# A change to a kernel

A Trainium2 kernel in Tile for eight cores. Each change is traced through the code before it is run; then its result is given, and at the end why.

## The inputs

From the reference program:

~~~python
D_MODEL = 1024
BATCH = 1
SEQ = 512
DEPTH = 1
N_MEM = 256
RMS_EPS = 1e-6
GN_EPS = 1e-5
ATT_HEADS = 8
ATT_HEAD_DIM = 64
ATT_WIDTH = ATT_HEADS * ATT_HEAD_DIM
ROT_DIM = ATT_HEAD_DIM // 4
ROPE_THETA = 500000.0
DILATED_PATTERNS = ((128, 1), (512, 4), (2048, 16))
RET_HEADS = 4
RET_HEAD_DIM = 128
RET_WIDTH = RET_HEADS * RET_HEAD_DIM
RET_CHUNK = 128
RET_ROPE_THETA = 10000.0
MIX_WIDTH = ATT_WIDTH + RET_WIDTH
IN_PROJ_WIDTH = 3 * ATT_WIDTH + 4 * RET_WIDTH
XATT_HEADS = 4
XATT_HEAD_DIM = D_MODEL // XATT_HEADS
FFN_HIDDEN = -(-(8 * D_MODEL) // (3 * 256)) * 256
kernel_name = "hymba_dilated_retention_hybrid_layer"
_drawn_inputs = setup_float32
def setup_float32(seed: int = 0) -> dict:
    key = jax.random.key(0)
    ks = jax.random.split(key, 20)
    def w(k, shape, fan_in):
        return jax.random.normal(k, shape, jnp.float32) * (fan_in ** -0.5)
    def gain(k, n):
        return 1.0 + 0.05 * jax.random.normal(k, (DEPTH, n), jnp.float32)
    return {
        "x": jax.random.normal(ks[0], (BATCH, SEQ, D_MODEL), jnp.float32),
        "mem": jax.random.normal(ks[1], (BATCH, N_MEM, D_MODEL), jnp.float32),
        "pre_mix_g": gain(ks[2], D_MODEL),
        "post_mix_g": gain(ks[3], D_MODEL),
        "w_in": w(ks[4], (DEPTH, D_MODEL, IN_PROJ_WIDTH), D_MODEL),
        "attn_gn_g": gain(ks[5], ATT_WIDTH),
        "ret_gn_g": gain(ks[6], RET_WIDTH),
        "w_out": w(ks[7], (DEPTH, MIX_WIDTH, D_MODEL), MIX_WIDTH),
        "pre_mem_g": gain(ks[8], D_MODEL),
        "post_mem_g": gain(ks[9], D_MODEL),
        "mem_norm_g": gain(ks[10], D_MODEL),
        "w_q_mem": w(ks[11], (DEPTH, D_MODEL, D_MODEL), D_MODEL),
        "w_kv_mem": w(ks[12], (DEPTH, D_MODEL, 2 * D_MODEL), D_MODEL),
        "w_o_mem": w(ks[13], (DEPTH, D_MODEL, D_MODEL), D_MODEL),
        "pre_ffn_g": gain(ks[14], D_MODEL),
        "post_ffn_g": gain(ks[15], D_MODEL),
        "w_gate_up": w(ks[16], (DEPTH, D_MODEL, 2 * FFN_HIDDEN), D_MODEL),
        "w_down": w(ks[17], (DEPTH, FFN_HIDDEN, D_MODEL), FFN_HIDDEN),
    }
def setup_float32(seed=0):
    import zlib
    import numpy as np
    out = dict(_drawn_inputs(seed))
    spreads = {}
    factors = {'ret_gn_g': 2.731}
    for name, (base, spread) in spreads.items():
        noise = np.random.default_rng([zlib.crc32(name.encode()), seed]).standard_normal(out[name].shape)
        drawn = base * np.exp(spread * noise) if base else spread * noise
        out[name] = __import__('jax').numpy.asarray(drawn.astype(out[name].dtype))
    for name, factor in factors.items():
        out[name] = (out[name] * factor).astype(out[name].dtype)
    return out
def setup_inputs():
    return {k: jnp.asarray(v).astype(jnp.bfloat16) for k, v in setup_float32(0).items()}
~~~

## The kernel

This version passes the check below.

~~~python
import math
import ml_dtypes
import numpy as np
import concourse.bass as bass
from concourse import mybir
from concourse.libnrt import PhysicalAddress
from concourse.replica_groups import get_dma_mask_from_physical, logical_to_physical_core_id
F32 = mybir.dt.float32
BF = mybir.dt.bfloat16
AF = mybir.ActivationFunctionType
OP = mybir.AluOpType
AX = mybir.AxisListType
GROUPS = [list(range(8))]
def input_shard_spec():
    return {"w_down": (None, ("core_a", "core_b", "hbm"), None)}
def _tables():
    p = np.arange(128)
    pos = (np.arange(4)[None, :] * 128 + p[:, None]).astype(np.float64)
    ident = np.eye(128)
    causal = (p[None, :] >= p[:, None]).astype(np.float64)
    inv = 10000.0 ** (-(np.arange(0, 128, 2) / 128.0))
    ang = pos[:, :, None] * inv
    cosr = np.cos(ang).reshape(128, 256)
    sinr = np.sin(ang).reshape(128, 256)
    inva = 500000.0 ** (-(np.arange(0, 16, 2) / 16.0))
    anga = pos[:, :, None] * inva
    ca, sa = np.cos(anga), np.sin(anga)
    acos = np.repeat(np.concatenate([ca, ca], -1)[:, :, None, :], 2, axis=2).reshape(128, 128)
    asin = np.repeat(np.concatenate([-sa, sa], -1)[:, :, None, :], 2, axis=2).reshape(128, 128)
    bfa = np.concatenate([acos, asin], 1).astype(ml_dtypes.bfloat16)
    bfb = np.concatenate([causal, cosr, sinr], 1).astype(ml_dtypes.bfloat16)
    delta = 384 + p[:, None] - np.arange(512)[None, :]
    c = ((delta >= 0) & (delta <= 128)).astype(int) + ((delta >= 0) & (delta % 4 == 0)) + ((delta >= 0) & (delta % 16 == 0))
    amask = np.where(c > 0, 8.0 * np.log(np.maximum(c, 1)), -1e30).astype(np.float32)
    gam = np.zeros((4, 128, 8), np.float32)
    for h in range(4):
        lg = math.log(1.0 - 2.0 ** (-5.0 - h))
        gam[h, :, 0:4] = 4e-5 * np.exp(-2.0 * lg * pos)
        gam[h, :, 4:8] = np.exp(-lg * pos) * 128 ** -0.5
    return ident.astype(ml_dtypes.bfloat16), bfa, bfb, amask, gam
def kernel(tc, ins, outs):
    nc = tc.nc
    out = outs[0]
    V, S, G, T = nc.vector, nc.scalar, nc.gpsimd, nc.tensor
    ident_np, bfa_np, bfb_np, amask_np, gam_np = _tables()
    ident_d = nc.inline_tensor(ident_np, name="c_ident")
    bfa_d = nc.inline_tensor(bfa_np, name="c_bfa")
    bfb_d = nc.inline_tensor(bfb_np, name="c_bfb")
    amask_d = nc.inline_tensor(amask_np, name="c_amask")
    gam_d = nc.inline_tensor(gam_np, name="c_gam")
    dma = nc.sync.dma_start
    pid = nc.sync.partition_id()
    c64 = nc.sync.snap(pid * 64)
    oth64 = nc.sync.snap(((pid // 2) * 2 + 1 - pid % 2) * 64)
    hd = nc.sync.snap(pid // 2)
    c128 = nc.sync.snap(hd * 128)
    h256 = nc.sync.snap(hd * 256)
    c352 = nc.sync.snap(pid * 352)
    ET = mybir.EngineType
    with tc.sbuf_pool(name="sb", bufs=1) as sb, tc.sbuf_pool(name="wk", bufs=2) as wk, tc.psum_pool(name="ps", bufs=1) as ps:
        def B(i, shape, dt=F32):
            return ps.tile(shape, dt, tag=f"b{i}", name=f"b{i}")
        yA = sb.tile([128, 8, 64], BF, name="yA")
        GK = ((0, 4), (1, 5), (2, 6, 3, 7))
        GA = [sb.tile([128, len(ks), 8, 128], BF, name=f"GA{i}") for i, ks in enumerate(GK)]
        VOA = sb.tile([128, 8, 1024], BF, name="VOA")
        hA = [sb.tile([128, 2, 8, 64], BF, name=f"hA{i}") for i in range(4)]
        RA = sb.tile([128, 8, 64], F32, name="RA")
        pA = [sb.tile([128, 8, w], BF, name=f"pA{i}") for i, w in enumerate((256, 128, 128))]
        oA = [sb.tile([128, 8, 256], BF, name=f"oA{i}") for i in range(2)]
        every = [yA, GA[0], VOA, *hA, RA, *pA[0:2], *oA, pA[2], GA[1], GA[2]]
        for t in oA:
            G.memset(t[:], 0.0)
        with tc.collective(replica_groups=GROUPS, shared_outs=[e[:] for e in every], sems=len(every)) as cc, tc.manual_schedule(engines={ET.PE, ET.Pool, ET.Activation, ET.DVE}):
            def send(i, src, **kw):
                inc = cc.remote_dma_broadcast_einops(every[i][:], src, remote_sem=cc.sems[i], **kw)
                cc.wait_inc(cc.sems[i], inc, acquire=[every[i][:]])
            grow = sb.tile([128, 128], BF, name="grow")
            grow2 = sb.tile([128, 128], BF, name="grow2")
            V.memset(grow[:], 0.0)
            V.memset(grow2[:], 0.0)
            nhalf = sb.tile([128, 8], F32, name="nhalf")
            V.memset(nhalf[:], -0.5)
            ones1 = sb.tile([1, 64], BF, name="ones1")
            V.memset(ones1[:], 1.0)
            warm = sb.tile([128, 512], BF, name="warm")
            V.memset(warm[:], 0.0)
            ident = sb.tile([128, 128], BF, name="ident")
            S.dma_start(out=ident[:], in_=ident_d[:, :])
            S.dma_start(out=grow[0:8, :], in_=ins["pre_mix_g"][0, :].rearrange("(k p) -> k p", p=128))
            x_sb = sb.tile([128, 4, 1024], BF, tag="a8", name="x_sb")
            dma(out=x_sb[:, 0, :], in_=ins["x"][0, 0:128, :])
            for t in range(1, 4):
                dma(out=x_sb[:, t, :], in_=ins["x"][0, t * 128:(t + 1) * 128, :])
            win = ins["w_in"][0].rearrange("(k p) (j c) -> p k j c", p=128, c=512)
            watt = sb.tile([128, 8, 192], BF, tag="d3", name="watt")
            for j in range(3):
                dma(out=watt[:, :, j * 64:(j + 1) * 64], in_=win[:, :, j, bass.ds(c64, 64)])
            bfa = sb.tile([128, 256], BF, name="bfa")
            dma(out=bfa[:], in_=bfa_d[:, :])
            acos = bfa[:, 0:128].rearrange("p (t j f) -> p t j f", t=4, j=2)
            asin = bfa[:, 128:256].rearrange("p (t j f) -> p t j f", t=4, j=2)
            wret = sb.tile([128, 8, 448], BF, tag="c7", name="wret")
            def load_wret(kc):
                ks = slice(kc * 4, kc * 4 + 4)
                dma(out=wret[:, ks, 0:128], in_=win[:, ks, 3, bass.ds(c128, 128)])
                dma(out=wret[:, ks, 128:256], in_=win[:, ks, 4, bass.ds(c128, 128)])
                dma(out=wret[:, ks, 256:320], in_=win[:, ks, 5, bass.ds(c64, 64)])
                dma(out=wret[:, ks, 320:384], in_=win[:, ks, 5, bass.ds(oth64, 64)])
                dma(out=wret[:, ks, 384:448], in_=win[:, ks, 6, bass.ds(c64, 64)])
            load_wret(0)
            amask = sb.tile([128, 512], F32, name="amask")
            dma(out=amask[:], in_=amask_d[:, :])
            load_wret(1)
            mem = sb.tile([128, 1024], BF, tag="e2", name="mem")
            dma(out=mem[:], in_=ins["mem"][0, bass.ds((pid % 2) * 128, 128), :])
            gmem = sb.tile([128, 1024], BF, name="gmem")
            dma(out=gmem[:], in_=ins["mem_norm_g"][0:1, :].to_broadcast([128, 1024]))
            bfb = sb.tile([128, 640], BF, name="bfb")
            dma(out=bfb[:], in_=bfb_d[:, :])
            causal = bfb[:, 0:128]
            cosr = bfb[:, 128:384].rearrange("p (t f) -> p t f", t=4)
            sinr = bfb[:, 384:640].rearrange("p (t f) -> p t f", t=4)
            wkv = sb.tile([128, 8, 512], BF, tag="a8", name="wkv")
            wkv_v = ins["w_kv_mem"][0].rearrange("(k p) (j c) -> p k j c", p=128, c=1024)
            def load_wkv(j):
                for kc in range(2):
                    ks = slice(kc * 4, kc * 4 + 4)
                    dma(out=wkv[:, ks, j * 256:(j + 1) * 256], in_=wkv_v[:, ks, j, bass.ds(h256, 256)])
            load_wkv(0)
            wq = sb.tile([128, 8, 256], BF, name="wq")
            wq_v = ins["w_q_mem"][0].rearrange("(k p) c -> p k c", p=128)
            for kc in range(2):
                ks = slice(kc * 4, kc * 4 + 4)
                dma(out=wq[:, ks, :], in_=wq_v[:, ks, bass.ds(h256, 256)])
            gam = sb.tile([128, 8], F32, name="gam")
            dma(out=gam[:], in_=gam_d[bass.ds(hd, 1), :, :].rearrange("o p f -> (o p) f"))
            for i, n in enumerate(["mem_norm_g", "pre_mem_g", "pre_ffn_g"]):
                dma(out=grow2[i * 8:(i + 1) * 8, :], in_=ins[n][0, :].rearrange("(k p) -> k p", p=128))
            dma(out=grow2[24:25, 0:64], in_=ins["attn_gn_g"][:, bass.ds(c64, 64)])
            dma(out=grow2[24:25, 64:128], in_=ins["ret_gn_g"][:, bass.ds(c64, 64)])
            load_wkv(1)
            wo = sb.tile([128, 2, 1024], BF, name="wo")
            wo_v = ins["w_o_mem"][0, bass.ds(h256, 256), :].rearrange("(k p) c -> p k c", p=128)
            for k in range(2):
                dma(out=wo[:, k, :], in_=wo_v[:, k, :])
            xown = sb.tile([128, 512], BF, name="xown")
            for n in range(2):
                dma(out=xown[n * 64:(n + 1) * 64, :], in_=ins["x"][0, bass.ds(c64, 64), n * 512:(n + 1) * 512])
            prow = sb.tile([1, 3, 1024], BF, name="prow")
            for i, nme in enumerate(["post_mix_g", "post_mem_g", "post_ffn_g"]):
                dma(out=prow[:, i, :], in_=ins[nme][0:1, :])
            wout = sb.tile([128, 8, 1024], BF, name="wout")
            for rc_ in range(4):
                for b in range(2):
                    dma(out=wout[b * 64:(b + 1) * 64, rc_ * 2:rc_ * 2 + 2, :], in_=ins["w_out"][0, b * 512 + rc_ * 128:b * 512 + rc_ * 128 + 128, :].rearrange("(r p) c -> p r c", p=64))
            def rsq(ssum, n, eps, name, w=1):
                v = sb.tile([128, w], F32, name=name + "v")
                r = sb.tile([128, w], F32, name=name)
                V.tensor_scalar(v[:], ssum, 1.0 / n, eps, OP.mult, OP.add)
                G.tensor_tensor(r[:], v[:], nhalf[:, 0:w], OP.pow)
                return r, v
            dummy = sb.tile([1, 8], F32, name="dummy")
            V.memset(dummy[:], 1.0)
            epsc = sb.tile([128, 1], F32, name="epsc")
            V.memset(epsc[:], 1e-6)
            def act_set(func):
                S.activation(dummy[:], dummy[:], func)
            def std(ssum, eps, name):
                d = sb.tile([128, 1], F32, name=name)
                S.activation(d[:], ssum, AF.Sqrt, scale=1.0 / 1024, bias=eps)
                return d
            def fill(n, bank):
                wps = B(bank, [128, 512])
                for _ in range(n):
                    T.matmul(wps[:], warm[:, 0:128], warm[:], start=True, stop=True)
            def gk(i, w):
                return gcol[:, i * 8:(i + 1) * 8].unsqueeze(2).to_broadcast([128, 8, w])
            fill(6, 5)
            gcol = sb.tile([128, 40], F32, name="gcol")
            ss1 = sb.tile([128, 4], F32, name="ss1")
            rstd1 = sb.tile([128, 4], F32, name="rstd1")
            xT = sb.tile([128, 8, 512], BF, tag="b8", name="xT")
            attP = [B(i, [128, 2, 256]) for i in range(2)]
            retP = [B(2 + i, [128, 512]) for i in range(3)]
            def att_proj(t):
                for k in range(8):
                    T.matmul(attP[t // 2][:, t % 2, 0:192], xT[:, k, t * 128:(t + 1) * 128], watt[:, k, :], start=(k == 0), stop=(k == 7))
            def ret_proj(t, ks):
                for k in ks:
                    T.matmul(retP[t][:, 0:448], xT[:, k, t * 128:(t + 1) * 128], wret[:, k, :], start=(k == 0), stop=(k == 7))
            c0, c1 = range(4), range(4, 8)
            gps = B(3, [128, 8], BF)
            T.transpose(gps[:], grow[0:8, :], ident[0:8, 0:8])
            V.tensor_copy(gcol[:, 0:8], gps[:])
            for t in range(4):
                junk = wk.tile([128, 1024], BF, tag="junk", name="junk")
                S.activation(junk[:], x_sb[:, t, :], AF.Square, accum_out=ss1[:, t:t + 1])
                if t == 0:
                    for hh in range(2):
                        xp = B(6 + hh, [128, 4, 128], BF)
                        for k in range(4):
                            T.transpose(xp[:, k, :], x_sb[:, 0, (hh * 4 + k) * 128:(hh * 4 + k + 1) * 128], ident[:])
                        V.tensor_tensor(xT[:, hh * 4:hh * 4 + 4, 0:128], xp[:], gcol[:, hh * 4:hh * 4 + 4].unsqueeze(2).to_broadcast([128, 4, 128]), OP.mult)
                else:
                    xp = B((6, 4, 6, 7)[t], [128, 8, 128], BF)
                    for k in range(8):
                        T.transpose(xp[:, k, :], x_sb[:, t, k * 128:(k + 1) * 128], ident[:])
                    V.tensor_tensor(xT[:, :, t * 128:(t + 1) * 128], xp[:], gk(0, 128), OP.mult)
                if t in (1, 2):
                    fill(2, 5)
                sv = wk.tile([128, 1], F32, name="sv")
                G.tensor_scalar(sv[:], ss1[:, t:t + 1], 1.0 / 1024, 1e-6, OP.mult, OP.add)
                G.tensor_tensor(rstd1[:, t:t + 1], sv[:], nhalf[:, 0:1], OP.pow)
            retP.append(B(5, [128, 512]))
            aqkv = sb.tile([128, 4, 192], BF, name="aqkv")
            for tp in range(2):
                for t in (tp * 2, tp * 2 + 1):
                    att_proj(t)
                for t in (tp * 2, tp * 2 + 1):
                    S.activation(aqkv[:, t, :], attP[tp][:, t % 2, 0:192], AF.Copy, scale=rstd1[:, t:t + 1])
            ret_proj(0, c0)
            ret_proj(1, c0)
            qk8 = aqkv[:, :, 0:128].rearrange("p t (j f) -> p t j f", j=2)
            ta = wk.tile([128, 4, 2, 16], F32, name="ta")
            tb = wk.tile([128, 4, 2, 16], F32, name="tb")
            V.tensor_tensor(ta[:], qk8[:, :, :, 0:16], acos, OP.mult)
            V.tensor_tensor(tb[:, :, :, 0:8], qk8[:, :, :, 8:16], asin[:, :, :, 0:8], OP.mult)
            V.tensor_tensor(tb[:, :, :, 8:16], qk8[:, :, :, 0:8], asin[:, :, :, 8:16], OP.mult)
            V.tensor_tensor(qk8[:, :, :, 0:16], ta[:], tb[:], OP.add)
            aTp = B(6, [128, 4, 128], BF)
            for t in range(4):
                T.transpose(aTp[:, t, :], aqkv[:, t, 0:128], ident[:])
            ret_proj(2, c0)
            ret_proj(3, range(2))
            aqT = sb.tile([64, 512], BF, name="aqT")
            akT = sb.tile([64, 512], BF, name="akT")
            V.tensor_copy(aqT[:], aTp[0:64].rearrange("p t f -> p (t f)"))
            S.copy(akT[:], aTp[64:128].rearrange("p t f -> p (t f)"))
            ssm = sb.tile([128, 1], F32, name="ssm")
            memn = sb.tile([128, 1024], BF, tag="f2", name="memn")
            junk = wk.tile([128, 1024], BF, tag="junk", name="junk")
            S.activation(junk[:], mem[:], AF.Square, accum_out=ssm[:])
            G.tensor_tensor(gmem[:], mem[:], gmem[:], OP.mult)
            vm = sb.tile([128, 1], F32, name="vm")
            rstm = sb.tile([128, 1], F32, name="rstm")
            G.tensor_scalar(vm[:], ssm[:], 1.0 / 1024, 1e-6, OP.mult, OP.add)
            G.tensor_tensor(rstm[:], vm[:], nhalf[:, 0:1], OP.pow)
            y_sb = sb.tile([128, 4, 128], BF, name="y_sb")
            amx = sb.tile([128, 4], F32, name="amx")
            anb = sb.tile([128, 4], F32, name="anb")
            al = sb.tile([128, 4], F32, name="al")
            aO = B(7, [128, 4, 64])
            ape, apT = {}, {}
            def att_s(t):
                n = (t + 1) * 128
                asp = B(t % 2, [128, 512])
                T.matmul(asp[:, 0:n], aqT[:, t * 128:(t + 1) * 128], akT[:, 0:n], start=True, stop=True)
                sm = wk.tile([128, 512], F32, tag="sm", name="sm")
                V.tensor_tensor_reduce(sm[:, 0:n], asp[:, 0:n], amask[:, 512 - n:512], 1.0, -3e38, OP.add, OP.max, amx[:, t:t + 1])
                V.tensor_scalar(anb[:, t:t + 1], amx[:, t:t + 1], -0.125, None, OP.mult)
                ape[t] = wk.tile([128, 512], BF, name=f"pe{t % 2}")
                S.activation(ape[t][:, 0:n], sm[:, 0:n], AF.Exp, bias=anb[:, t:t + 1], scale=0.125, accum_out=al[:, t:t + 1])
            def att_t(t0):
                n = 2 * t0 + 3
                pTp = B(6 if t0 == 0 else 1, [128, 7, 128], BF)
                pT = wk.tile([128, 7, 128], BF, name="pT")
                i = 0
                for t in (t0, t0 + 1):
                    for J in range(t + 1):
                        T.transpose(pTp[:, i, :], ape[t][:, J * 128:(J + 1) * 128], ident[:])
                        apT[t, J] = pT[:, i, :]
                        i += 1
                apT[t0] = (pT, pTp, n)
            def att_tc(t0):
                pT, pTp, n = apT[t0]
                (S.copy if t0 else V.tensor_copy)(pT[:, 0:n], pTp[:, 0:n])
            def att_o(t):
                for J in range(t + 1):
                    T.matmul(aO[:, t, :], apT[t, J], aqkv[:, J, 128:192], start=(J == 0), stop=(J == t))
            rsb = sb.tile([128, 4, 448], BF, name="rsb")
            rrot = sb.tile([128, 4, 2, 128], BF, name="rrot")
            rc = [wk.tile([128, 2, 2, 2, 64], BF, name="rc") for _ in range(2)]
            rs = [wk.tile([128, 2, 2, 2, 64], BF, name="rs") for _ in range(2)]
            def ret_ev(t):
                S.activation(rsb[:, t, :], retP[t][:, 0:448], AF.Copy, scale=rstd1[:, t:t + 1])
            def ret_rope(tp):
                t0 = tp * 2
                q4 = rsb[:, t0:t0 + 2, 0:256].rearrange("p t (a f) -> p t a f", a=4)
                cb = cosr[:, t0:t0 + 2, :].unsqueeze(2).to_broadcast([128, 2, 4, 64])
                sbc = sinr[:, t0:t0 + 2, :].unsqueeze(2).to_broadcast([128, 2, 4, 64])
                V.tensor_tensor(rc[tp][:].rearrange("p t j h f -> p t (j h) f"), q4, cb, OP.mult)
                V.tensor_tensor(rs[tp][:].rearrange("p t j h f -> p t (j h) f"), q4, sbc, OP.mult)
                rc4 = rc[tp][:].rearrange("p t j h f -> p (t j) h f")
                rs4 = rs[tp][:].rearrange("p t j h f -> p (t j) h f")
                ro = rrot[:, t0:t0 + 2].rearrange("p t j (h f) -> p (t j) h f", h=2)
                V.tensor_tensor(ro[:, :, 0, :], rc4[:, :, 0, :], rs4[:, :, 1, :], OP.subtract)
                V.tensor_tensor(ro[:, :, 1, :], rc4[:, :, 1, :], rs4[:, :, 0, :], OP.add)
            att_s(0)
            att_s(1)
            ret_proj(3, range(2, 4))
            att_s(2)
            att_s(3)
            ret_proj(0, c1)
            pair = sb.tile([128, 256], F32, name="pair")
            G.tensor_tensor(pair[:, 0:128].rearrange("p (a f) -> p a f", a=2), ident[:, 0:64].unsqueeze(1).to_broadcast([128, 2, 64]), ident[:, 64:128].unsqueeze(1).to_broadcast([128, 2, 64]), OP.add)
            G.tensor_tensor(pair[:, 128:256].rearrange("p (a f) -> p a f", a=4), pair[:, 0:32].unsqueeze(1).to_broadcast([128, 4, 32]), pair[:, 32:64].unsqueeze(1).to_broadcast([128, 4, 32]), OP.add)
            ret_proj(1, c1)
            ret_ev(0)
            att_t(0)
            att_tc(0)
            ret_ev(1)
            ret_proj(2, c1)
            ret_ev(2)
            V.tensor_scalar(memn[:], gmem[:], rstm[:], None, OP.mult)
            ret_rope(0)
            ret_proj(3, c1)
            ret_ev(3)
            rT = [B(2 + j, [128, 4, 128], BF) for j in range(2)]
            def ret_t(tp):
                for t in (tp * 2, tp * 2 + 1):
                    for j in range(2):
                        T.transpose(rT[j][:, t, :], rrot[:, t, j, :], ident[:])
            wqT = sb.tile([128, 2, 1024], BF, name="wqT")
            def wq_t(d, bank):
                wp = B(bank, [128, 8, 128], BF)
                for k in range(8):
                    T.transpose(wp[:, k, :], wq[:, k, d * 128:(d + 1) * 128], ident[:])
                return wp
            def wq_c(wp, d, hh, copy):
                copy(wqT[:, d, hh * 512:(hh + 1) * 512], wp[:, hh * 4:hh * 4 + 4, :].rearrange("p k f -> p (k f)"))
            mTp = B(0, [128, 8, 128], BF)
            for k in range(8):
                T.transpose(mTp[:, k, :], memn[:, k * 128:(k + 1) * 128], ident[:])
            ret_t(0)
            att_t(2)
            ret_rope(1)
            memT = sb.tile([128, 8, 128], BF, name="memT")
            for hh in range(2):
                S.copy(memT[:, hh * 4:hh * 4 + 4, :], mTp[:, hh * 4:hh * 4 + 4, :])
            rqT = sb.tile([128, 512], BF, name="rqT")
            rkT = sb.tile([128, 512], BF, name="rkT")
            S.copy(rqT[:, 0:256], rT[0][:, 0:2].rearrange("p t f -> p (t f)"))
            S.copy(rkT[:, 0:256], rT[1][:, 0:2].rearrange("p t f -> p (t f)"))
            att_o(0)
            att_o(1)
            wp0 = wq_t(0, 6)
            wp1 = wq_t(1, 4)
            wq_c(wp0, 0, 0, V.tensor_copy)
            ret_t(1)
            V.tensor_copy(rqT[:, 256:512], rT[0][:, 2:4].rearrange("p t f -> p (t f)"))
            V.tensor_copy(rkT[:, 256:512], rT[1][:, 2:4].rearrange("p t f -> p (t f)"))
            rth = sb.tile([128, 4, 64], F32, name="rth")
            S.activation(rth[:], rsb[:, :, 384:448], AF.Tanh, scale=0.5)
            att_tc(2)
            rgs = sb.tile([128, 4, 64], F32, name="rgs")
            G.tensor_tensor(rgs[:], rth[:], rsb[:, :, 384:448], OP.mult)
            G.tensor_tensor(rgs[:], rgs[:], rsb[:, :, 384:448], OP.add)
            kvp = B(5, [128, 4, 128])
            kvT = sb.tile([128, 4, 128], BF, name="kvT")
            def kv_mm(d):
                for k in range(8):
                    T.matmul(kvp[:, d, :], wkv[:, k, d * 128:(d + 1) * 128], memT[:, k, :], start=(k == 0), stop=(k == 7))
            kv_mm(0)
            rST = sb.tile([128, 4, 512], BF, name="rST")
            wq_c(wp0, 0, 1, V.tensor_copy)
            for J, bk in enumerate((0, 2, 3, 6)):
                sp = B(bk, [128, 512])
                n = 512 - 128 * J
                T.matmul(sp[:, 0:n], rkT[:, J * 128:(J + 1) * 128], rqT[:, J * 128:512], start=True, stop=True)
                V.scalar_tensor_tensor(rST[:, J, J * 128:(J + 1) * 128], sp[:, 0:128], gam[:, 4 + J:5 + J], causal, OP.mult, OP.mult)
                if J < 3:
                    S.activation(rST[:, J, (J + 1) * 128:512], sp[:, 128:n], AF.Copy, scale=gam[:, 4 + J:5 + J])
            kv_mm(1)
            att_o(2)
            att_o(3)
            asq = wk.tile([128, 4, 64], F32, name="asq")
            S.activation(asq[:], aO[:], AF.Square)
            S.copy(kvT[:, 0:2], kvp[:, 0:2])
            wq_c(wp1, 1, 0, V.tensor_copy)
            wq_c(wp1, 1, 1, S.copy)
            ass = sb.tile([128, 4], F32, name="ass")
            V.tensor_reduce(ass[:], asq[:], AX.X, OP.add)
            al2 = sb.tile([128, 4], F32, name="al2")
            V.scalar_tensor_tensor(al2[:], al[:], 1e-6, al[:], OP.mult, OP.mult)
            av = sb.tile([128, 4], F32, name="av")
            V.scalar_tensor_tensor(av[:], ass[:], 1.0 / 64, al2[:], OP.mult, OP.add)
            ars = sb.tile([128, 4], F32, name="ars")
            G.tensor_tensor(ars[:], av[:], nhalf[:, 0:4], OP.pow)
            rO = [B(b, [128, 2, 128]) for b in (0, 2)]
            rst = sb.tile([128, 4, 6], F32, name="rst")
            rmv = sb.tile([128, 4, 2], F32, name="rmv")
            rve = sb.tile([128, 4], F32, name="rve")
            rrs = sb.tile([128, 4], F32, name="rrs")
            rn = sb.tile([128, 4, 64], F32, name="rn")
            for tp in range(2):
                t0 = tp * 2
                for t in (t0, t0 + 1):
                    for J in range(t + 1):
                        T.matmul(rO[tp][:, t - t0, :], rST[:, J, t * 128:(t + 1) * 128], rsb[:, J, 256:384], start=(J == 0), stop=(J == t))
                for t in (t0, t0 + 1):
                    V.bn_stats(rst[:, t, :], rO[tp][:, t - t0, :])
                for t in (t0, t0 + 1):
                    V.bn_aggr(rmv[:, t, :], rst[:, t, :])
                V.scalar_tensor_tensor(rve[:, t0:t0 + 2], rmv[:, t0:t0 + 2, 1], 4.0, gam[:, t0:t0 + 2], OP.mult, OP.add)
                G.tensor_tensor(rrs[:, t0:t0 + 2], rve[:, t0:t0 + 2], nhalf[:, 0:2], OP.pow)
            Gm_ = sb.tile([128, 8, 128], BF, tag="e2", name="Gm")
            Gm = [Gm_[:, 0:2], Gm_[:, 2:4], Gm_[:, 4:8]]
            gp = [B(b, [128, 4, 128]) for b in (6, 4)]
            for hh, kset in enumerate(((0, 4, 1, 5), (2, 6, 3, 7))):
                for i, kk in enumerate(kset):
                    for d in range(2):
                        T.matmul(gp[hh][:, i, :], wqT[:, d, kk * 128:(kk + 1) * 128], kvT[:, d, :], start=(d == 0), stop=(d == 1))
            S.copy(Gm[0], gp[0][:, 0:2])
            send(1, Gm[0], repeat="R p k m -> S p k R m")
            kv_mm(2)
            kv_mm(3)
            for t in range(4):
                V.scalar_tensor_tensor(rn[:, t, :], rO[t // 2][:, t % 2, 0:64], rmv[:, t, 0:1], rgs[:, t, :], OP.subtract, OP.mult)
            for t in range(4):
                S.activation(y_sb[:, t, 0:64], aO[:, t, :], AF.Copy, scale=ars[:, t:t + 1])
            V.tensor_tensor(y_sb[:, :, 64:128], rn[:], rrs[:].unsqueeze(2).to_broadcast([128, 4, 64]), OP.mult)
            gps2 = B(1, [128, 64], BF)
            T.transpose(gps2[:, 0:25], grow2[0:25, :], ident[0:25, 0:25])
            S.copy(gcol[:, 8:33], gps2[:, 0:25])
            yTp = B(3, [128, 4, 128], BF)
            for t in range(4):
                T.transpose(yTp[:, t, :], y_sb[:, t, :], ident[:])
            yT = sb.tile([128, 512], BF, name="yT")
            V.tensor_scalar(yT[:], yTp[:].rearrange("p t f -> p (t f)"), gcol[:, 32:33], None, OP.mult)
            send(0, yT[:].rearrange("p (s f) -> p s f", s=8), rearrange="R p S f -> S p R f")
            S.copy(kvT[:, 2:4], kvp[:, 2:4])
            S.copy(Gm[1], gp[0][:, 2:4])
            S.copy(Gm[2], gp[1][:])
            for i in (1, 2):
                send(12 + i, Gm[i], repeat="R p k m -> S p k R m")
            VOm = sb.tile([128, 1024], BF, tag="f2", name="VOm")
            for hh in range(2):
                vp = B((1, 6)[hh], [128, 512])
                for d in range(2):
                    T.matmul(vp[:], kvT[:, 2 + d, :], wo[:, d, hh * 512:(hh + 1) * 512], start=(d == 0), stop=(d == 1))
                (V.tensor_copy if hh else S.copy)(VOm[:, hh * 512:(hh + 1) * 512], vp[:])
            send(2, VOm[:], repeat="R p c -> S p R c")
            def square_sum(src, w=256):
                jk = wk.tile([128, w], BF, name=f"jk{w}")
                s1 = wk.tile([128, 1], F32, name="s1")
                S.activation(jk[:], src, AF.Square, accum_out=s1[:])
                return s1
            def pair_sum(parts, bank, pr=0):
                tot = B(bank, [128, 1])
                for i, s1 in enumerate(parts):
                    T.matmul(tot[:], pair[:, pr * 128:(pr + 1) * 128], s1[:], start=(i == 0), stop=(i == len(parts) - 1))
                return tot
            def row_mm(banks, groups, lhs, rhs):
                ya = [B(b, [128, 256]) for b in banks]
                for g in groups:
                    for ch in range(2):
                        for r in g:
                            for n in range(2):
                                T.matmul(ya[ch][n * 64:(n + 1) * 64, :], lhs(r), rhs(r, n * 512 + ch * 256), start=(r == groups[0][0]), stop=(r == groups[-1][-1]))
                return ya
            def post_add(ya, i, res, nm, mid):
                tmp = wk.tile([128, 512], F32, tag="sm", name="ptmp")
                xn = sb.tile([128, 512], BF, name=nm)
                sq = [square_sum(ya[0][:])]
                V.tensor_tensor(tmp[:, 0:256], ya[0][:], gpost[:, i, 0:256], OP.mult)
                sq.append(square_sum(ya[1][:]))
                fill(2, 5)
                tot = pair_sum(sq, 6)
                sd = std(tot[:], epsc[:], nm + "r")
                mid()
                V.tensor_tensor(tmp[:, 256:512], ya[1][:], gpost[:, i, 256:512], OP.mult)
                V.reciprocal(sd[:], sd[:])
                for ch in range(2):
                    V.scalar_tensor_tensor(xn[:, ch * 256:(ch + 1) * 256], tmp[:, ch * 256:(ch + 1) * 256], sd[:], res[:, ch * 256:(ch + 1) * 256], OP.mult, OP.add)
                return xn
            gpost = sb.tile([128, 2, 512], BF, name="gpost")
            gpostq = sb.tile([128, 256], BF, name="gpostq")
            def gain(i, bank):
                gq = B(bank, [128, 512])
                for n in range(2):
                    T.matmul(gq[n * 64:(n + 1) * 64, :], ones1[:], prow[:, i, n * 512:(n + 1) * 512], start=True, stop=True)
                S.copy(gpost[:, i, :], gq[:])
            gain(0, 3)
            act_set(AF.Sqrt)
            ya = row_mm((6, 7), [list(range(8))], lambda r: yA[:, r, :], lambda r, c: wout[:, r, c:c + 256])
            gq4 = B(0, [128, 256])
            def gains():
                gain(1, 3)
                for q in range(4):
                    T.matmul(gq4[q * 32:(q + 1) * 32, :], ones1[:, 0:32], prow[:, 2, q * 256:(q + 1) * 256], start=True, stop=True, tile_position=(0, q * 32))
                fill(3, 5)
            x1 = post_add(ya, 0, xown, "x1", gains)
            wgu = sb.tile([128, 8, 2, 352], BF, name="wgu")
            x1T = sb.tile([128, 4, 2, 64], BF, name="x1T")
            sq = []
            for i in range(2):
                x1Tp = B((4, 1)[i], [128, 2, 2, 64], BF)
                for c in range(2):
                    T.transpose(x1Tp[:, c].rearrange("p n f -> p (n f)"), x1[:, (i * 2 + c) * 128:(i * 2 + c + 1) * 128], ident[:])
                V.tensor_tensor(x1T[:, i * 2:i * 2 + 2], x1Tp[:], gcol[:, 16:24].rearrange("p (n c) -> p c n", c=4)[:, i * 2:i * 2 + 2].unsqueeze(3).to_broadcast([128, 2, 2, 64]), OP.mult)
                sq.append(square_sum(x1[:, i * 256:(i + 1) * 256]))
            V.tensor_copy(wgu[0:1, 0, 0, 0:1], x1[0:1, 0:1])
            V.tensor_copy(wgu[0:1, 4, 0, 0:1], x1[0:1, 0:1])
            wgu_v = ins["w_gate_up"][0].rearrange("(k p) (j c) -> p k j c", p=128, c=2816)
            for kc in range(2):
                ks = slice(kc * 4, kc * 4 + 4)
                for j in range(2):
                    dma(out=wgu[:, ks, j, :], in_=wgu_v[:, ks, j, bass.ds(c352, 352)])
            S.copy(gpostq[:], gq4[:])
            act_set(AF.Exp)
            scp = [B((2, 3)[h], [128, 256]) for h in range(2)]
            def score(h, i):
                for j, k in enumerate(GK[i]):
                    for hp in range(2):
                        T.matmul(scp[h][hp * 64:(hp + 1) * 64], x1T[:, k % 4, k // 4, :], GA[i][:, j, hp * 4 + h * 2:hp * 4 + h * 2 + 2, :].rearrange("p r m -> p (r m)"), start=(i == 0 and j == 0), stop=(i == 2 and j == 3))
            for i in range(2):
                for h in range(2):
                    score(h, i)
            tot = pair_sum(sq, 6)
            score(0, 2)
            score(1, 2)
            r2, _ = rsq(tot[:], 1024, 1e-6, "r2")
            r2s = sb.tile([128, 1], F32, name="r2s")
            V.tensor_scalar(r2s[:], r2[:], 1.0 / 16, None, OP.mult)
            fill(5, 5)
            cmx = sb.tile([128, 2], F32, name="cmx")
            cnb = sb.tile([128, 2], F32, name="cnb")
            cl = sb.tile([128, 2], F32, name="cl")
            crl = sb.tile([128, 2], F32, name="crl")
            cp = sb.tile([128, 2, 256], BF, name="cp")
            cT = sb.tile([128, 4, 2, 64], BF, name="cT")
            for h in range(2):
                V.tensor_reduce(cmx[:, h:h + 1], scp[h][:], AX.X, OP.max)
                V.tensor_scalar(cnb[:, h:h + 1], cmx[:, h:h + 1], r2s[:], -1.0, OP.mult, OP.mult)
                S.activation(cp[:, h, :], scp[h][:], AF.Exp, bias=cnb[:, h:h + 1], scale=r2s[:], accum_out=cl[:, h:h + 1])
            for h in range(2):
                V.reciprocal(crl[:, h:h + 1], cl[:, h:h + 1])
                V.tensor_scalar(cp[:, h, :], cp[:, h, :], crl[:, h:h + 1], None, OP.mult)
                cTp = B((1, 4)[h], [128, 2, 2, 64], BF)
                for b in range(2):
                    T.transpose(cTp[:, b].rearrange("p n f -> p (n f)"), cp[:, h, b * 128:(b + 1) * 128], ident[:])
                (V.tensor_copy if h else S.copy)(cT[:, 2 * h:2 * h + 2], cTp[:])
                if h == 0:
                    act_set(AF.Sqrt)
                    fill(2, 5)
            ya = row_mm((0, 7), [[0, 4, 1, 5], [2, 6, 3, 7]], lambda r: cT[:, r % 4, r // 4, :], lambda r, c: VOA[:, r, c:c + 256])
            x2 = post_add(ya, 1, x1, "x2", lambda: fill(4, 5))
            hT = [sb.tile([128, 2, 64], BF, name=f"hT{i}") for i in range(4)]
            sq = []
            for c in range(4):
                hTp = B((4, 1, 2, 3)[c], [128, 2, 64], BF)
                T.transpose(hTp[:].rearrange("p n f -> p (n f)"), x2[:, c * 128:(c + 1) * 128], ident[:])
                V.tensor_tensor(hT[c][:], hTp[:], gcol[:, 24 + c:32:4].unsqueeze(2).to_broadcast([128, 2, 64]), OP.mult)
                send(3 + c, hT[c][:], repeat="R p n f -> S p n R f")
                if c % 2:
                    sq.append(square_sum(x2[:, (c - 1) * 128:(c + 1) * 128]))
            fill(2, 7)
            tot = pair_sum(sq, 6)
            r3, _ = rsq(tot[:], 1024, 1e-6, "r3")
            fill(1, 7)
            x2q = [sb.tile([128, 256], BF, name=f"x2q{i}") for i in range(2)]
            for hf in range(2):
                for q in range(4):
                    dma(out=x2q[hf][q * 32:(q + 1) * 32, :], in_=x2[(q // 2) * 64 + hf * 32:(q // 2) * 64 + hf * 32 + 32, (q % 2) * 256:(q % 2) * 256 + 256])
            wd = sb.tile([128, 3, 1024], BF, tag="c7", name="wd")
            V.tensor_copy(wd[0:1, 0, 0:1], hT[3][0:1, 0, 0:1])
            V.tensor_copy(wd[0:1, 2, 0:1], hT[3][0:1, 0, 0:1])
            dma(out=wd[:, 0:2, :], in_=ins["w_down"][0, 0:256, :].rearrange("(k p) c -> p k c", p=128))
            dma(out=wd[0:96, 2, :], in_=ins["w_down"][0, 256:352, :])
            RAh = RA[:].rearrange("p r (h f) -> p h r f", h=2)
            hid = sb.tile([128, 3, 2, 8, 32], BF, tag="d3", name="hid")
            gu = [[B(ht * 2 + j, [128, 8, 2, 32]) for j in range(2)] for ht in range(3)]
            def up_mm(cs, ht):
                w = 128 if ht < 2 else 96
                for j in range(2):
                    for c in cs:
                        for n in range(2):
                            T.matmul(gu[ht][j][0:w].rearrange("p r h f -> p (r h f)"), wgu[:, n * 4 + c, j, ht * 128:ht * 128 + w], hA[c][:, n].rearrange("p r f -> p (r f)"), start=(c == 0 and n == 0), stop=(c == 3 and n == 1))
            for ht in range(3):
                up_mm((0,), ht)
            Rp = B(7, [128, 64])
            T.matmul(Rp[:], r3[0:64, :].to_broadcast([64, 128]), pair[0:64, 0:64], start=True, stop=True)
            act_set(AF.Tanh)
            Rm = sb.tile([128, 64], F32, name="Rm")
            V.tensor_copy(Rm[:], Rp[:])
            send(7, Rm[:], repeat="R p f -> S p R f")
            for ht in range(3):
                up_mm((1,), ht)
            for ht in range(3):
                up_mm((2, 3), ht)
                w = 128 if ht < 2 else 96
                gv, uv = [gu[ht][j][0:w].rearrange("p r h f -> p h r f") for j in range(2)]
                parts = [(0, 2)] if ht < 2 else [(0, 1), (1, 2)]
                gt = wk.tile([128, 2, 8, 32], F32, tag="junk", name="gt")
                th = wk.tile([128, 2, 8, 32], F32, tag="sm", name="th")
                gw = wk.tile([128, 2, 8, 32], F32, name="gw")
                for a, b in parts:
                    V.tensor_tensor(gt[0:w, a:b], gv[:, a:b], RAh[0:w, a:b], OP.mult)
                    S.activation(th[0:w, a:b], gt[0:w, a:b], AF.Tanh, scale=0.5)
                for a, b in parts:
                    V.tensor_tensor(gw[0:w, a:b], gt[0:w, a:b], uv[:, a:b], OP.mult)
                    V.scalar_tensor_tensor(hid[0:w, ht, a:b], th[0:w, a:b], 1.0, gw[0:w, a:b], OP.add, OP.mult)
            part_ = sb.tile([128, 2, 8, 256], BF, tag="b8", name="part")
            part = [part_[:, i] for i in range(2)]
            dps = [[B(b, [128, 2, 256]) for b in (6, 7, 0, 1)], None]
            def down_mm(hf, sp_, s2, hts):
                for ht in hts:
                    w = 128 if ht < 2 else 96
                    for q in range(4):
                        T.matmul(dps[hf][sp_][q * 32:(q + 1) * 32, s2, :], hid[0:w, ht, hf, sp_ * 2 + s2, :], wd[0:w, ht, q * 256:(q + 1) * 256], start=(ht == 0), stop=(ht == 2), tile_position=(0, q * 32))
            for sp_ in range(4):
                down_mm(0, sp_, 0, (0, 1))
            def stats():
                tot = B(2, [128, 2])
                eps4 = sb.tile([128, 2], F32, name="eps4")
                for hf in range(2):
                    s1 = square_sum(x2q[hf][:], 256)
                    T.matmul(tot[:, hf:hf + 1], pair[:, 128:256], s1[:], start=True, stop=True)
                act_set(AF.Sqrt)
                V.tensor_scalar(eps4[:], tot[:], 4e-6 / 1024, 4e-12, OP.mult, OP.add)
                return eps4
            for hf in range(2):
                if hf:
                    dps[1] = [B(b, [128, 2, 256]) for b in (3, 2, 4, 5)]
                for sp_ in range(4):
                    down_mm(hf, sp_, 0, (0, 1, 2) if hf else (2,))
                    down_mm(hf, sp_, 1, (0, 1, 2))
                    if hf == 0 and sp_ == 0:
                        eps4 = stats()
                    pc = S.copy if sp_ % 2 == hf else V.tensor_copy
                    pc(part[hf][:, sp_ * 2:sp_ * 2 + 2, :], dps[hf][sp_][:])
                if hf == 0:
                    send(8, part[0], rearrange="R p S f -> S p R f")
                else:
                    for ch in range(2):
                        send((9, 12)[ch], part[1][:, :, ch * 128:ch * 128 + 128], rearrange="R p S f -> S p R f")
            for hf in range(2):
                w = 256 >> hf
                y4 = [B(6 + hf - ch, [128, w]) for ch in range(hf + 1)]
                src = [pA[0]] if hf == 0 else pA[1:]
                s1 = []
                for ch in range(hf + 1):
                    for r in range(8):
                        T.matmul(y4[ch][:], ident[:], src[ch][:, r, :], start=(r == 0), stop=(r == 7))
                    s1.append(square_sum(y4[ch][:], w))
                if hf == 0:
                    fill(2, 2)
                tot = pair_sum(s1, hf, 1)
                if hf == 0:
                    fill(3, 2)
                sd = std(tot[:], eps4[:, hf:hf + 1], f"r4{hf}")
                tmp = wk.tile([128, 256], F32, tag="sm", name="tmp4")
                for ch in range(hf + 1):
                    V.tensor_tensor(tmp[:, ch * w:ch * w + w], y4[ch][:], gpostq[:, ch * w:ch * w + w], OP.mult)
                V.reciprocal(sd[:], sd[:])
                x3 = sb.tile([128, 256], BF, name=f"x3{hf}")
                V.scalar_tensor_tensor(x3[:], tmp[:], sd[:], x2q[hf][:], OP.mult, OP.add)
                for arm in tc.SwitchCoreId([ET.Pool]):
                    rank = arm.logical % 8
                    chip = [logical_to_physical_core_id(arm.logical - rank + q, arm.node_id_4) for q in range(8)]
                    dst = PhysicalAddress.from_phys(chip[0], node_id=arm.node_id_4)
                    mask = [get_dma_mask_from_physical(q, chip[0]) for q in chip]
                    cc.remote_dma(oA[hf][:, rank, :], x3[:], remote_sem=cc.sems[10 + hf], pid=dst.pnc, routing_id=dst.rid, dma_engine_mask=mask[rank])
                    if rank == 0:
                        cc.wait_inc(cc.sems[10 + hf], sum(bin(m).count("1") for m in mask), acquire=[oA[hf][:]])
                for q in range(4):
                    dma(out=out[0, :, q * 256:(q + 1) * 256].rearrange("(r h p) f -> h p r f", h=2, p=32)[hf], in_=oA[hf][q * 32:(q + 1) * 32, :, :])
~~~

## The check

Each version is built for the chip and then run in the instruction-level simulator with its race detector on. The run must end, and the outputs must be finite and agree with the reference within bounds. A version can fail by a data race, a semaphore race, a deadlock, NaN or inf, wrong values, a read of memory that it has not written, or a refusal by the build. The simulator fills memory that was never written with NaN and refuses most reads of bytes that still belong to an earlier tile. Tile gives a tile its slot at its first write; tiles of one tag take their slots in the order in which the code first writes them, while other ready work may be reordered; a deadlock over slots is found when the kernel is built.

## Change 1, to the kernel above

~~~diff
--- before.py
+++ after.py
@@ -61,7 +61,7 @@
         def B(i, shape, dt=F32):
             return ps.tile(shape, dt, tag=f"b{i}", name=f"b{i}")
         yA = sb.tile([128, 8, 64], BF, name="yA")
-        GK = ((0, 4), (1, 5), (2, 6, 3, 7))
+        GK = ((0,), (4, 1, 5), (2, 6, 3, 7))
         GA = [sb.tile([128, len(ks), 8, 128], BF, name=f"GA{i}") for i, ks in enumerate(GK)]
         VOA = sb.tile([128, 8, 1024], BF, name="VOA")
         hA = [sb.tile([128, 2, 8, 64], BF, name=f"hA{i}") for i in range(4)]
@@ -121,6 +121,8 @@
             causal = bfb[:, 0:128]
             cosr = bfb[:, 128:384].rearrange("p (t f) -> p t f", t=4)
             sinr = bfb[:, 384:640].rearrange("p (t f) -> p t f", t=4)
+            gam = sb.tile([128, 8], F32, name="gam")
+            dma(out=gam[:], in_=gam_d[bass.ds(hd, 1), :, :].rearrange("o p f -> (o p) f"))
             wkv = sb.tile([128, 8, 512], BF, tag="a8", name="wkv")
             wkv_v = ins["w_kv_mem"][0].rearrange("(k p) (j c) -> p k j c", p=128, c=1024)
             def load_wkv(j):
@@ -133,27 +135,27 @@
             for kc in range(2):
                 ks = slice(kc * 4, kc * 4 + 4)
                 dma(out=wq[:, ks, :], in_=wq_v[:, ks, bass.ds(h256, 256)])
-            gam = sb.tile([128, 8], F32, name="gam")
-            dma(out=gam[:], in_=gam_d[bass.ds(hd, 1), :, :].rearrange("o p f -> (o p) f"))
-            for i, n in enumerate(["mem_norm_g", "pre_mem_g", "pre_ffn_g"]):
-                dma(out=grow2[i * 8:(i + 1) * 8, :], in_=ins[n][0, :].rearrange("(k p) -> k p", p=128))
-            dma(out=grow2[24:25, 0:64], in_=ins["attn_gn_g"][:, bass.ds(c64, 64)])
-            dma(out=grow2[24:25, 64:128], in_=ins["ret_gn_g"][:, bass.ds(c64, 64)])
             load_wkv(1)
             wo = sb.tile([128, 2, 1024], BF, name="wo")
             wo_v = ins["w_o_mem"][0, bass.ds(h256, 256), :].rearrange("(k p) c -> p k c", p=128)
             for k in range(2):
                 dma(out=wo[:, k, :], in_=wo_v[:, k, :])
+            wout = sb.tile([128, 8, 1024], BF, name="wout")
             xown = sb.tile([128, 512], BF, name="xown")
+            prow = sb.tile([1, 3, 1024], BF, name="prow")
+            tiny = [(grow2[i * 8:(i + 1) * 8, :], ins[n][0, :].rearrange("(k p) -> k p", p=128)) for i, n in enumerate(["mem_norm_g", "pre_mem_g", "pre_ffn_g"])]
+            tiny.append((grow2[24:25, 0:64], ins["attn_gn_g"][:, bass.ds(c64, 64)]))
+            tiny.append((grow2[24:25, 64:128], ins["ret_gn_g"][:, bass.ds(c64, 64)]))
+            for i, n in enumerate(["post_mix_g", "post_mem_g", "post_ffn_g"]):
+                tiny.append((prow[:, i, :], ins[n][0:1, :]))
             for n in range(2):
-                dma(out=xown[n * 64:(n + 1) * 64, :], in_=ins["x"][0, bass.ds(c64, 64), n * 512:(n + 1) * 512])
-            prow = sb.tile([1, 3, 1024], BF, name="prow")
-            for i, nme in enumerate(["post_mix_g", "post_mem_g", "post_ffn_g"]):
-                dma(out=prow[:, i, :], in_=ins[nme][0:1, :])
-            wout = sb.tile([128, 8, 1024], BF, name="wout")
+                tiny.append((xown[n * 64:(n + 1) * 64, :], ins["x"][0, bass.ds(c64, 64), n * 512:(n + 1) * 512]))
             for rc_ in range(4):
                 for b in range(2):
                     dma(out=wout[b * 64:(b + 1) * 64, rc_ * 2:rc_ * 2 + 2, :], in_=ins["w_out"][0, b * 512 + rc_ * 128:b * 512 + rc_ * 128 + 128, :].rearrange("(r p) c -> p r c", p=64))
+                    for o, i_ in tiny[:2] if rc_ < 1 else tiny[:1]:
+                        dma(out=o, in_=i_)
+                    tiny = tiny[2:] if rc_ < 1 else tiny[1:]
             def rsq(ssum, n, eps, name, w=1):
                 v = sb.tile([128, w], F32, name=name + "v")
                 r = sb.tile([128, w], F32, name=name)
@@ -345,9 +347,8 @@
             att_o(0)
             att_o(1)
             wp0 = wq_t(0, 6)
+            ret_t(1)
             wp1 = wq_t(1, 4)
-            wq_c(wp0, 0, 0, V.tensor_copy)
-            ret_t(1)
             V.tensor_copy(rqT[:, 256:512], rT[0][:, 2:4].rearrange("p t f -> p (t f)"))
             V.tensor_copy(rkT[:, 256:512], rT[1][:, 2:4].rearrange("p t f -> p (t f)"))
             rth = sb.tile([128, 4, 64], F32, name="rth")
@@ -361,32 +362,21 @@
             def kv_mm(d):
                 for k in range(8):
                     T.matmul(kvp[:, d, :], wkv[:, k, d * 128:(d + 1) * 128], memT[:, k, :], start=(k == 0), stop=(k == 7))
-            kv_mm(0)
             rST = sb.tile([128, 4, 512], BF, name="rST")
-            wq_c(wp0, 0, 1, V.tensor_copy)
-            for J, bk in enumerate((0, 2, 3, 6)):
+            wq_c(wp0, 0, 0, V.tensor_copy)
+            for J, bk in enumerate((0, 2, 3, 1)):
                 sp = B(bk, [128, 512])
                 n = 512 - 128 * J
                 T.matmul(sp[:, 0:n], rkT[:, J * 128:(J + 1) * 128], rqT[:, J * 128:512], start=True, stop=True)
                 V.scalar_tensor_tensor(rST[:, J, J * 128:(J + 1) * 128], sp[:, 0:128], gam[:, 4 + J:5 + J], causal, OP.mult, OP.mult)
                 if J < 3:
                     S.activation(rST[:, J, (J + 1) * 128:512], sp[:, 128:n], AF.Copy, scale=gam[:, 4 + J:5 + J])
-            kv_mm(1)
             att_o(2)
             att_o(3)
+            kv_mm(0)
             asq = wk.tile([128, 4, 64], F32, name="asq")
             S.activation(asq[:], aO[:], AF.Square)
-            S.copy(kvT[:, 0:2], kvp[:, 0:2])
-            wq_c(wp1, 1, 0, V.tensor_copy)
-            wq_c(wp1, 1, 1, S.copy)
-            ass = sb.tile([128, 4], F32, name="ass")
-            V.tensor_reduce(ass[:], asq[:], AX.X, OP.add)
-            al2 = sb.tile([128, 4], F32, name="al2")
-            V.scalar_tensor_tensor(al2[:], al[:], 1e-6, al[:], OP.mult, OP.mult)
-            av = sb.tile([128, 4], F32, name="av")
-            V.scalar_tensor_tensor(av[:], ass[:], 1.0 / 64, al2[:], OP.mult, OP.add)
-            ars = sb.tile([128, 4], F32, name="ars")
-            G.tensor_tensor(ars[:], av[:], nhalf[:, 0:4], OP.pow)
+            wq_c(wp0, 0, 1, V.tensor_copy)
             rO = [B(b, [128, 2, 128]) for b in (0, 2)]
             rst = sb.tile([128, 4, 6], F32, name="rst")
             rmv = sb.tile([128, 4, 2], F32, name="rmv")
@@ -398,20 +388,34 @@
                 for t in (t0, t0 + 1):
                     for J in range(t + 1):
                         T.matmul(rO[tp][:, t - t0, :], rST[:, J, t * 128:(t + 1) * 128], rsb[:, J, 256:384], start=(J == 0), stop=(J == t))
+                if tp == 0:
+                    kv_mm(1)
+                    S.copy(kvT[:, 0:2], kvp[:, 0:2])
+                    wq_c(wp1, 1, 0, S.copy)
                 for t in (t0, t0 + 1):
                     V.bn_stats(rst[:, t, :], rO[tp][:, t - t0, :])
                 for t in (t0, t0 + 1):
                     V.bn_aggr(rmv[:, t, :], rst[:, t, :])
                 V.scalar_tensor_tensor(rve[:, t0:t0 + 2], rmv[:, t0:t0 + 2, 1], 4.0, gam[:, t0:t0 + 2], OP.mult, OP.add)
                 G.tensor_tensor(rrs[:, t0:t0 + 2], rve[:, t0:t0 + 2], nhalf[:, 0:2], OP.pow)
+                if tp == 0:
+                    ass = sb.tile([128, 4], F32, name="ass")
+                    V.tensor_reduce(ass[:], asq[:], AX.X, OP.add)
+                    al2 = sb.tile([128, 4], F32, name="al2")
+                    V.scalar_tensor_tensor(al2[:], al[:], 1e-6, al[:], OP.mult, OP.mult)
+                    av = sb.tile([128, 4], F32, name="av")
+                    V.scalar_tensor_tensor(av[:], ass[:], 1.0 / 64, al2[:], OP.mult, OP.add)
+                    ars = sb.tile([128, 4], F32, name="ars")
+                    G.tensor_tensor(ars[:], av[:], nhalf[:, 0:4], OP.pow)
+                    wq_c(wp1, 1, 1, V.tensor_copy)
             Gm_ = sb.tile([128, 8, 128], BF, tag="e2", name="Gm")
-            Gm = [Gm_[:, 0:2], Gm_[:, 2:4], Gm_[:, 4:8]]
+            Gm = [Gm_[:, 0:1], Gm_[:, 1:4], Gm_[:, 4:8]]
             gp = [B(b, [128, 4, 128]) for b in (6, 4)]
             for hh, kset in enumerate(((0, 4, 1, 5), (2, 6, 3, 7))):
                 for i, kk in enumerate(kset):
                     for d in range(2):
                         T.matmul(gp[hh][:, i, :], wqT[:, d, kk * 128:(kk + 1) * 128], kvT[:, d, :], start=(d == 0), stop=(d == 1))
-            S.copy(Gm[0], gp[0][:, 0:2])
+            S.copy(Gm[0], gp[0][:, 0:1])
             send(1, Gm[0], repeat="R p k m -> S p k R m")
             kv_mm(2)
             kv_mm(3)
@@ -430,7 +434,7 @@
             V.tensor_scalar(yT[:], yTp[:].rearrange("p t f -> p (t f)"), gcol[:, 32:33], None, OP.mult)
             send(0, yT[:].rearrange("p (s f) -> p s f", s=8), rearrange="R p S f -> S p R f")
             S.copy(kvT[:, 2:4], kvp[:, 2:4])
-            S.copy(Gm[1], gp[0][:, 2:4])
+            S.copy(Gm[1], gp[0][:, 1:4])
             S.copy(Gm[2], gp[1][:])
             for i in (1, 2):
                 send(12 + i, Gm[i], repeat="R p k m -> S p k R m")
@@ -483,6 +487,7 @@
                 S.copy(gpost[:, i, :], gq[:])
             gain(0, 3)
             act_set(AF.Sqrt)
+            fill(5, 5)
             ya = row_mm((6, 7), [list(range(8))], lambda r: yA[:, r, :], lambda r, c: wout[:, r, c:c + 256])
             gq4 = B(0, [128, 256])
             def gains():
@@ -514,12 +519,11 @@
                 for j, k in enumerate(GK[i]):
                     for hp in range(2):
                         T.matmul(scp[h][hp * 64:(hp + 1) * 64], x1T[:, k % 4, k // 4, :], GA[i][:, j, hp * 4 + h * 2:hp * 4 + h * 2 + 2, :].rearrange("p r m -> p (r m)"), start=(i == 0 and j == 0), stop=(i == 2 and j == 3))
-            for i in range(2):
-                for h in range(2):
+            for h in range(2):
+                for i in range(3):
                     score(h, i)
-            tot = pair_sum(sq, 6)
-            score(0, 2)
-            score(1, 2)
+                    if h == 0 and i == 1:
+                        tot = pair_sum(sq, 6)
             r2, _ = rsq(tot[:], 1024, 1e-6, "r2")
             r2s = sb.tile([128, 1], F32, name="r2s")
             V.tensor_scalar(r2s[:], r2[:], 1.0 / 16, None, OP.mult)
~~~

### Trace

1. The diff, in order.
 - `GK` becomes `((0,), (4, 1, 5), (2, 6, 3, 7))`. GA0 is now [128,1,8,128] and GA1 is [128,3,8,128].
 - The `gam` load moves ahead of `wkv`.
 - The loads of `grow2`, `prow` and `xown` become a list `tiny`, interleaved with the `wout` loads.
 - `ret_t(1)` moves before `wq_t(1, 4)`, and `wq_c(wp0, 0, 0)` moves after `rgs`.
 - `kv_mm(0)` moves after `att_o(3)`. `wq_c(wp0, 0, 1)` moves after `asq`. The fourth `sp` changes from bank 6 to bank 1.
 - `kv_mm(1)`, the first `kvT` copy, the `ass` to `ars` chain and both `wp1` copies move into the `tp == 0` trip. The two `wp1` copies swap engines.
 - The `Gm` slices become 0:1, 1:4, 4:8, with matching `gp[0]` slices.
 - `fill(5, 5)` is added before the first `row_mm`.
 - The score loop becomes h-outer, with `pair_sum(sq, 6)` inside it.

2. GK and Gm. `gp[0]` is filled for `(0, 4, 1, 5)`, so its index 0 is k=0 and indices 1..3 are k=4,1,5. `S.copy(Gm[0], gp[0][:, 0:1])` gives GK[0], `S.copy(Gm[1], gp[0][:, 1:4])` gives GK[1], and `Gm[2]` takes all of `gp[1]` for (2,6,3,7). The copies cover `Gm_` 0:1, 1:4 and 4:8, eight blocks with no hole or overlap. Total GA size stays 1+3+4 = 8 blocks.

3. The sends. `every` has yA at 0, GA0 at 1, VOA at 2, hA at 3..6, RA at 7, pA0 and pA1 at 8 and 9, oA at 10 and 11, pA2 at 12, GA1 at 13 and GA2 at 14. `send(1, Gm[0])` targets GA0, and `send(12 + i, Gm[i])` targets 13 and 14. For send 1 the source is [128,1,128] and the destination [128,1,8,128]; for send 13 they are [128,3,128] and [128,3,8,128]. Both fit "R p k m -> S p k R m". `inc` is returned by each call and passed to its own `wait_inc`, so no constant goes stale. Could k=1 upset the pattern? The axis is still present in both shapes. The helper's inside is not printed; nothing printed depends on k exceeding 1.

4. The `tiny` list. Its length is 3 + 2 + 3 + 2 = 10. The (rc_, b) trips: (0,0) issues 2, leaving 8; (0,1) issues 2, leaving 6; (1,0) issues 1, leaving 5; and so on to (3,1), which issues the last and leaves 0. All ten are issued.
 Rows 0..23 of `grow2` come from three loads, row 24 from two 64-column loads. `prow` gets indices 0..2 and `xown` both halves. The comprehension keeps its own `i` and `n`; the later loop's `n` is rebound by `for n in range(2)`. The list holds access patterns made at append time, so later rebinding does not alter them.
 `xown`, `prow` and `wout` are created before their patterns, under separate default tags in a one-buffer pool, so no slot is shared. `grow2` is memset by DVE near the start; Tile tracks that write before the loads. Its reader, `T.transpose(gps2[:, 0:25], grow2[0:25, :], ...)`, is traced much later.

5. The `gam` move. Its own tag, still written by one DMA before the first read in the `rST` loop. The `wkv` load must wait for `x_sb` in tag a8; putting `gam` ahead of it adds no wait on the queue.

6. Bank 6 and bank 1. `wp0` holds bank 6 until `wq_c(wp0, 0, 1, V.tensor_copy)`, now after the `rST` loop. A fourth `sp` on bank 6 would have made PE wait on a DVE copy that stands behind that `sp`'s own reader. The list is now `(0, 2, 3, 1)`.
 Who holds bank 1? `att_s(3)` uses it, then `att_t(2)` puts `pTp` there, released by `att_tc(2)`. That is `S.copy`, standing before the loop on ACT. Its input was transposed earlier on PE, so it can finish. The J=3 `sp` has only the DVE reader. The next bank-1 tile, `gps2`, comes later than that reader. This closes.

7. Banks 0, 2, 3 for J=0..2. Bank 0 held `mTp`, read by the two `memT` copies earlier on ACT. Banks 2 and 3 held `rT`, whose last readers are the two DVE copies into `rqT` and `rkT` columns 256:512. These follow `ret_t(1)` and precede the loop. `ret_t(1)` writes rT before `wq_t(1, 4)`, which uses bank 4, last held by `retP[2]` and read by `ret_ev(2)`. No wait points backward.

8. `kvp` on bank 5. `retP[3]` was read by `ret_ev(3)`. PE now runs the four `sp`, `att_o(2)`, `att_o(3)`, `kv_mm(0)`, the `rO[0]` matmuls, `kv_mm(1)`, the `rO[1]` matmuls, then `gp`. Does the start of `kv_mm(1)` harm d=0? The Trainium skill's page on PSUM says `first_mm` clears bits and not data, and d=0 is already finished. The `rO` groups in between use banks 0 and 2. `S.copy(kvT[:, 0:2], ...)` follows `kv_mm(1)`, so both halves are written.

9. Queue cycles across the `tp` loop. ACT order: the three `rST` activations, `asq`, the `kvT` copy, `wq_c(wp1, 1, 0)`. DVE order: the `rST` diagonals, `wq_c(wp0, 0, 1)`, `bn_stats` and `bn_aggr` for t=0,1, `rve`, `ass`, `al2`, `av`, `wq_c(wp1, 1, 1)`, then t=2,3.
 `asq` needs `att_o(3)`, which needs only `apT` copies already done. `ass` needs `asq`, which waits on nothing DVE does later. `rO[0]` on bank 0 needs `sp` J=0 released by a DVE and an ACT read, both earlier; `rO[1]` on bank 2 likewise from J=1. Pool runs `rrs` 0:2, `ars`, `rrs` 2:4, each fed by an earlier DVE line. `ars` exists before the `y_sb` activation.

10. `wqT` and `gp`. The four quarter writes are (0,0), (0,1), (1,0), (1,1), all traced before the `gp` matmuls. `gp` on bank 6 waits for both `wp0` copies, and bank 4 for both `wp1` copies. The halves of `wp1` are read by ACT and DVE in one bank; the skill's PSUM page makes two engines on one bank a collision even for reads. Both reads are of one PSUM tensor, and Tile orders same-bank pairs of two engines within a tensor. The same holds for `sp` J=0..2.

11. `fill(5, 5)`. Its first bank-5 predecessor is `kvp`, last read by `S.copy(kvT[:, 2:4], ...)`, earlier on ACT and needing only `kv_mm(3)`. The fill reads `warm`, memset at the start, and its result is never read. The next `fill(2, 5)` is on the same engine.

12. Scores. For h=0: i=0 has one j (start), i=1 three, i=2 four, with stop at j=3; then h=1 alike. Eight k values each, as before. Start at i=0, j=0 is issued once per `hp`, on partitions 0-63 and 64-127, hence separate quadrants of one bank. `pair_sum` on bank 6 falls inside the open h=0 group on bank 2, so its start clears another bank only. Bank 6 earlier held `tot` in `post_add`, read by `std` on ACT; `sq` has its two entries already. `tot` is assigned at h=0, i=1, before `rsq`.

13. Weighing. The riskiest new access is the J=3 `sp` on bank 1, closed by `att_tc(2)` being an ACT copy ahead of the loop. Next is the smaller GA0, closed by `Gm` and `GK` changing together. No fault stands on any step; what remains is the unseen remote-DMA helper with a size-one axis. The forecast is that the version passes.

Verdict before the run: it passes the check (chance of passing: 91 in 100).

### Result

The version passed the check.

## Why change 1 passed

A near version deadlocked:

~~~text
concourse.bass_interp.DeadlockException: Deadlock detected!
Tile b6_531 (needed by I-532, InstMatmult from kernel.py::370) is waiting for a slot of tag 'b6' (without tag= or offset=, a tile's tag is its name) of pool 'ps' (bufs=1); all of that tag's slots are held by b6_485.
If the tiles on a line above must be live at the same time, raise bufs= for their tag or give some of them another tag.
Core 0, ins I-533, InstTensorScalarPtr from kernel.py::371 deadlocked waiting for instruction I-532, InstMatmult from kernel.py::370 to complete in instruction I-533
[cut]
~~~

From that version to this one:

~~~diff
--- before.py
+++ after.py
@@ -365,5 +365,5 @@
             rST = sb.tile([128, 4, 512], BF, name="rST")
             wq_c(wp0, 0, 0, V.tensor_copy)
-            for J, bk in enumerate((0, 2, 3, 6)):
+            for J, bk in enumerate((0, 2, 3, 1)):
                 sp = B(bk, [128, 512])
                 n = 512 - 128 * J
~~~

The place most likely to break is bank 6 under the reordered DVE work. `wp0 = wq_t(0, 6)` holds tag b6, in a pool with `bufs=1`, until both copies out of it have run. The change moves `wq_c(wp0, 0, 1, V.tensor_copy)` to after the `rST` loop.

With the old bank list, the J=3 `sp` would ask for b6 inside that loop. Its matmul would wait for the late DVE copy, while its own reader, `V.scalar_tensor_tensor(rST[:, J, ...`, stands ahead of that copy on DVE, whose instructions `tc.manual_schedule` keeps in code order. That closes a cycle.

The near version differs only in `(0, 2, 3, 6)`. Its message names the matmul I-532 waiting for tag b6, held by b6_485, and the TensorScalarPtr I-533 waiting on I-532. The holder is `wp0`: tiles of one tag are first written in code order, and `wp0` is the last b6 tile that the code writes before this `sp`.

`for J, bk in enumerate((0, 2, 3, 1))` avoids this. Bank 1 was last held by `pTp` of `att_t(2)`, and `att_tc(2)` frees it by an `S.copy` before the loop. In the kernel before the change bank 6 was safe because `wq_c(wp0, 0, 1, V.tensor_copy)` stood before the loop.

On a chip. No chip run of this version is shown, and a pass in the simulator leaves that open.

The trace in hindsight. Step 6 decided it: it describes the b6 cycle that the near version then showed, and closes bank 1 by `att_tc(2)`. Step 11 holds: the next tile of bank 5 after the new `fill(5, 5)` is that of `fill(2, 5)` in `post_add`, also written by PE. 10 `tiny` loads, 8 `Gm` blocks and 8 k values recount correctly. Step 3 left the helper's size-one axis open; the pass settles that it builds and gives right values in the simulator.

To carry over. When a copy out of a single-slot PSUM tile is moved later on an engine that `tc.manual_schedule` keeps in code order, check that no tile of the same tag is needed by an instruction that now stands ahead of that copy on that engine.
